# A change to a kernel

A Trainium2 kernel in raw Bass. Each change is traced through the code before it is run; then its result is given, and at the end why.

## The inputs

From the reference program:

~~~python
D_MODEL = 1024
BATCH = 1
SEQ = 512
DEPTH = 2
CHUNK = 64
N_META = 16
HEAD_DIM = 64
N_Q_HEADS = D_MODEL // HEAD_DIM
N_KV_HEADS = N_Q_HEADS // 4
GROUP = N_Q_HEADS // N_KV_HEADS
WINDOW = 128
WINDOW_CHUNKS = WINDOW // CHUNK
CONV_CH = D_MODEL
CONV_K = 31
D_FF = ((8 * D_MODEL // 3 + 127) // 128) * 128
Q_W = N_Q_HEADS * HEAD_DIM
KV_W = N_KV_HEADS * HEAD_DIM
P_IN = 2 * CONV_CH + Q_W + 2 * KV_W + 2 * D_MODEL
EPS = 1e-6
NEG = -1e30
kernel_name = "hybrid_conformer_swa_sink_meta"
_drawn_inputs = setup_inputs
def setup_inputs(seed: int = 0) -> dict:
    key = jax.random.key(seed)
    ks = jax.random.split(key, 24)
    nrm = lambda k, shape, s: jax.random.normal(k, shape, jnp.float32) * s
    gain = lambda k, shape: 1.0 + nrm(k, shape, 0.05)
    return {
        "x": nrm(ks[0], (BATCH, SEQ, D_MODEL), 1.0),
        "meta_tokens": nrm(ks[1], (N_META, D_MODEL), 1.0),
        "ffn1_norm": gain(ks[2], (DEPTH, D_MODEL)),
        "ffn1_w_in": nrm(ks[3], (DEPTH, D_MODEL, 2 * D_FF), D_MODEL ** -0.5),
        "ffn1_w_out": nrm(ks[4], (DEPTH, D_FF, D_MODEL), D_FF ** -0.5),
        "mix_norm": gain(ks[5], (DEPTH, D_MODEL)),
        "w_in": nrm(ks[6], (DEPTH, D_MODEL, P_IN), D_MODEL ** -0.5),
        "gate_bias": nrm(ks[7], (DEPTH, 2 * D_MODEL), 0.02),
        "conv_w": nrm(ks[8], (DEPTH, CONV_K, CONV_CH), CONV_K ** -0.5),
        "conv_b": nrm(ks[9], (DEPTH, CONV_CH), 0.02),
        "conv_ln_g": gain(ks[10], (DEPTH, CONV_CH)),
        "conv_ln_b": nrm(ks[11], (DEPTH, CONV_CH), 0.02),
        "conv_w_out": nrm(ks[12], (DEPTH, CONV_CH, D_MODEL), CONV_CH ** -0.5),
        "q_norm": gain(ks[13], (DEPTH, HEAD_DIM)),
        "k_norm": gain(ks[14], (DEPTH, HEAD_DIM)),
        "attn_sinks": nrm(ks[15], (DEPTH, N_Q_HEADS), 0.5),
        "attn_w_out": nrm(ks[16], (DEPTH, Q_W, D_MODEL), Q_W ** -0.5),
        "w_out": nrm(ks[17], (DEPTH, D_MODEL, D_MODEL), D_MODEL ** -0.5),
        "ffn2_norm": gain(ks[18], (DEPTH, D_MODEL)),
        "ffn2_w_in": nrm(ks[19], (DEPTH, D_MODEL, 2 * D_FF), D_MODEL ** -0.5),
        "ffn2_w_out": nrm(ks[20], (DEPTH, D_FF, D_MODEL), D_FF ** -0.5),
    }
def setup_inputs(seed=0):
    import zlib
    import numpy as np
    out = dict(_drawn_inputs(seed))
    spreads = {}
    factors = {'gate_bias': 8.0,
     'conv_b': 3.191,
     'conv_ln_b': 6.589,
     'q_norm': 8.0,
     'k_norm': 8.0,
     'attn_sinks': 8.0}
    for name, (base, spread) in spreads.items():
        noise = np.random.default_rng([zlib.crc32(name.encode()), seed]).standard_normal(out[name].shape)
        drawn = base * np.exp(spread * noise) if base else spread * noise
        out[name] = __import__('jax').numpy.asarray(drawn.astype(out[name].dtype))
    for name, factor in factors.items():
        out[name] = (out[name] * factor).astype(out[name].dtype)
    return out
~~~

## The kernel

This version passes the check below. Parts that the changes do not touch are left out, as marked.

~~~python
from contextlib import ExitStack
import concourse.bass as bass
from concourse import mybir
F32, F32R = mybir.dt.float32, mybir.dt.float32r
ACT = mybir.ActivationFunctionType
ALU = mybir.AluOpType
AX = mybir.AxisListType
P = 128
DEPTH, D, SEQ, META = 2, 1024, 512, 16
CHUNK, HD, CONV_K = 64, 64, 31
FF = 2816
NT = META + SEQ
NH = NT // 2
LAST = DEPTH - 1
KD, KF = D // P, FF // P
KB = KF // 2
NQ, NKV = D // HD, D // HD // 4
GROUPS = NKV
NCH = SEQ // CHUNK
PAD = CHUNK - META
WIN = 2 * CHUNK
# ... lines 22 to 28 left out
R_FFN1, R_MIX, R_FFN2, R_CB, R_LG, R_LB, R_GA, R_GB, R_CW = range(9)
ROWS = R_CW + CONV_K
TB_GATE, TB_CONV = R_GA * DEPTH, R_CW * DEPTH
A, B, GA, GB = "a", "b", "ga", "gb"
# ... lines 33 to 36 left out
    [(GA, 4), (GB, 4), (GA, 5), (GB, 5), (GA, 6), (GB, 6), (GA, 7), (GB, 7)],
]
CONSTS = 4
PAR, PAR_SINK = 16 * 10, 16 * 2
PRE = 2
GB_N = 11
TAPS = (9, 8, 7, 6, 7, 8, 3, 7, 4, 5, 8)
LATE = 9
U_SLOTS = 4
LN_SUMS = 2 * KD - 1
B_IN1, B_OUT1, B_MIX = 0, 2 * KF, 2 * KF + 2 * KD
B_ATT = B_MIX + GROUPS * GB_N
B_CONV, B_MO = B_ATT + KD, B_ATT + 2 * KD
B_IN2 = B_MO + KD
B_OUT2 = B_IN2 + 2 * KF
NBLK = B_OUT2 + 2 * KD
T_IN1, T_OUT1, T_MIX = 0, 2 * KF, 2 * KF + KD
T_ATT = T_MIX + GROUPS * GB_N
T_CONV, T_MO = T_ATT + KD, T_ATT + 2 * KD
T_IN2 = T_MO + KD
T_OUT2 = T_IN2 + 2 * KF
NOUT = T_OUT2 + KD
NPOS = 1 + NCH
SB = 3
NBAT = NPOS // SB
WK = WIN + META
# ... lines 63 to 84 left out
def build(nc, x, meta_tokens, ffn1_norm, ffn1_w_in, ffn1_w_out, mix_norm, w_in, gate_bias, conv_w,
# ... lines 86 to 89 left out
    with ctx:
        def sb(name, shape, dt=F32, at=ctx):
            return at.enter_context(nc.sbuf_tensor(name, shape, dt))
        def sem(name):
            return ctx.enter_context(nc.semaphore(name))
        resid = sb("resid", [P, KD, NT])
        xh, xl = sb("xh", [P, KD, NT], F32R), sb("xl", [P, KD, NT], F32R)
# ... lines 97 to 100 left out
        ident, ones = sb("ident", [P, P]), sb("ones", [P, P])
        prm = sb("prm", [P, KD, DEPTH * ROWS])
        lp = sb("lp", [P, KD, ROWS])
        gnext = sb("gnext", [P, KD])
        qk = sb("qk", [HD, 4])
        gkq = sb("gkq", [HD, DEPTH])
        lgkq = sb("lgkq", [HD, 1])
        sink = sb("sink", [P, DEPTH, GROUPS, 2])
        lsink = sb("lsink", [P, GROUPS, 2])
        qstd = sb("qstd", [P, NPOS, 2])
        qrms, nqrms = sb("qrms", [P, NPOS, 2]), sb("nqrms", [P, NPOS, 2])
        smax, negm = sb("smax", [P, SB, 2]), sb("negm", [P, SB, 2])
        sdif, sexp = sb("sdif", [P, SB, 2]), sb("sexp", [P, SB, 2])
        psum, rden = sb("psum", [P, SB, 2]), sb("rden", [P, SB, 2])
        eps1, eps64, halves = sb("eps1", [P, 1]), sb("eps64", [P, 1]), sb("halves", [P, 2])
# ... lines 116 to 127 stand in the diff
        cv = sb("cv", [P, KD, NT], at=mix)
        ub = sb("ub", [P, U_SLOTS, CONV_K - 1 + NT], at=mix)
        kvp = sb("kvp", [P, PAD + NT], at=mix)
        kn = sb("kn", [P, 2, PAD + NT], at=mix)
        qb = sb("qb", [P, NT, 2], at=mix)
        vw = sb("vw", [P, NCH, HD], at=mix)
        vm = sb("vm", [MB, P], at=mix)
        pw = sb("pw", [P, 2, PW], at=mix)
        pt = sb("pt", [P, 2, P], at=mix)
        ptm = sb("ptm", [MB, P], at=mix)
        gates_at = ExitStack()
        ga, gb = sb("ga", [P, KD, NT], at=gates_at), sb("gb", [P, KD, NT], at=gates_at)
# ... lines 140 to 148 stand in the diff
        po = ctx.enter_context(nc.psum_tensor("po", [P, 4, 512], F32))
        pstat = ctx.enter_context(nc.psum_tensor("pstat", [P, 2, 512], F32))
        ptr = ctx.enter_context(nc.psum_tensor("ptr", [P, 512], F32))
        pov = ctx.enter_context(nc.psum_tensor("pov", [P, 512], F32))
        qss = pov[:, 0:2 * NPOS].rearrange("p (n h) -> p n h", h=2)
        sflat = pstat[:, :, :].rearrange("p b n -> p (b n)")
        scr = pstat[:, :, 0:SB * WK].rearrange("p b (r k) -> p b r k", k=WK)
        def score_col(i, h):
            return (2 * i + h) // SB * 512 + (2 * i + h) % SB * WK
        def s_win(i):
            a, step = score_col(i, 0), score_col(i, 1) + META - score_col(i, 0)
            return sflat[:, a:a + 2 * step].rearrange("p (h n) -> p h n", h=2)[:, :, 0:WIN]
        def drops(l, which):
            return l == LAST and which == 2
        def first(post):
            return META if post else 0
        def bank(ps, post):
            return ps[:, 0:1, 0:SEQ] if post else ps[:, 0:2, 0:NH]
        def slot(s, post=False):
            return bank(po[:, 2 * s:2 * s + 2, :], post)
        def cols(ap, post=False):
# ... lines 170 to 178 left out
        raw_in = [sem("raw_in0"), sem("raw_in1")]
        hi_done = sem("hi_done")
# ... lines 181 to 187 stand in the diff
        x_hi, x_sq, x_lo = sem("x_hi"), sem("x_sq"), sem("x_lo")
        acc_done = sem("acc_done")
        stat_ready, std_ready, rms_ready = sem("stat_ready"), sem("std_ready"), sem("rms_ready")
        silu_done, sr_done = sem("silu_done"), sem("sr_done")
        h_hi, h_lo = sem("h_hi"), sem("h_lo")
        lay = sem("lay")
        qsq_ready, ksq_ready = sem("qsq_ready"), sem("ksq_ready")
        qk_stat = sem("qk_stat")
        qstd_ready, kstd_ready, v_ready = sem("qstd_ready"), sem("kstd_ready"), sem("v_ready")
        qrms_ready, krms_ready, kn_ready = sem("qrms_ready"), sem("krms_ready"), sem("kn_ready")
        kn_dup = sem("kn_dup")
        tanh_done, u_ready = sem("tanh_done"), sem("u_ready")
        s_ready, mask_done, m_ready = sem("s_ready"), sem("mask_done"), sem("m_ready")
        max_step, neg_step = sem("max_step"), sem("neg_step")
        exp_done, p_ready = sem("exp_done"), sem("p_ready")
        tr_ready, pt_ready, pv_done = sem("tr_ready"), sem("pt_ready"), sem("pv_done")
        o_hi, o_lo = sem("o_hi"), sem("o_lo")
        conv_step = sem("conv_step")
        den_step, lay0 = sem("den_step"), sem("lay0")
# ... lines 207 to 210 left out
        fin_tr, fin_cp, fin_out = sem("fin_tr"), sem("fin_cp"), sem("fin_out")
# ... lines 212 to 214 left out
        def tile(l, n):
            return l * NOUT + n
        def norm(l, which):
            return l * 3 + which
        def lead(l):
            return 1 if l == LAST else 0
        def place(l, g, pos):
            if l == LAST:
                return l * GROUPS * NPOS + g * (NPOS - 1) + pos - 1
            return (l * GROUPS + g) * NPOS + pos
        def o_from(l, b):
            return tok0(max(b * SB, lead(l)))
        def short(l, g, i):
# ... lines 228 to 236 stand in the diff
                    sp.dma_start(dst, src).then_inc(raw_in[s], 16)
            def square(l, n, s, w, col, layer=None):
                src = rows(w)
# ... lines 240 to 247 left out
            def ffn_loads(l, n_in, n_out, w_i, w_o, start):
                with sp.Fori(start, KF) as t:
                    ffn_pair(l, l, n_in, w_i, t)
                src = rows(w_o)
                with sp.Fori(0, KD) as m:
                    for s in range(2):
                        load_block(l, n_out + 2 * m + s, s, [
                            (raw[:, s, a:b, :],
                             src[:, bass.ds(l, 1), s * KB + a:s * KB + b, bass.ds(m * P, P)]
# ... lines 257 to 262 stand in the diff
                for g in range(GROUPS):
                    for i in range(GB_N):
                        n = B_MIX + g * GB_N + i
# ... lines 266 to 278 left out
                        if i == 7:
                            sp.wait_ge(kn_ready, l * GROUPS + g + 1)
                            sp.dma_start(kn[HD:P, 1, PAD:], kn[0:HD, 0, PAD:]).then_inc(kn_dup, 16)
                for n0, w in ((B_ATT, attn_w_out), (B_CONV, conv_w_out), (B_MO, w_out)):
                    with sp.Fori(0, KD // 2) as i:
                        for s in range(2):
                            square(l, n0 + 2 * i + s, s, w, i * 2 * P + s * P)
# ... lines 286 to 295 stand in the diff
            nc.gpsimd.memset(ident[:, :], 0.0).then_inc(const_done, 1)
            nc.gpsimd.memset(ones[:, :], 1.0).then_inc(const_done, 1)
            nc.gpsimd.memset(eps1[:, :], EPS).then_inc(const_done, 1)
            pool.wait_ge(const_done, 3)
            nc.gpsimd.affine_select(out=ident[:, :], in_=ident[:, :], compare_op=ALU.not_equal, fill=1.0,
# ... lines 301 to 305 left out
            for l in range(DEPTH):
                for n0, count, k in ((B_IN1, 2 * KF, KD), (B_OUT1, 2 * KD, KB),
                                     (B_MIX, B_IN2 - B_MIX, KD),
                                     (B_IN2, 2 * KF, KD), (B_OUT2, 2 * KD, KB)):
                    with pool.Fori(0, count // 2) as i:
                        for s in range(2):
                            lo(l, n0 + 2 * i + s, s, k)
# ... lines 313 to 330 stand in the diff
                act.wait_ge(blk_used, pair * 2 + s + 1)
                func(wh[:, s, 0:k, :], raw[:, s, 0:k, :], ACT.Copy).then_inc(hi_done, 1)
            def x_parts(l, which, m, s, gain):
                act.wait_ge(acc_done, norm(l, which) * (KD + 2) + m + 1)
                t = first(drops(l, which))
                xm = resid[:, bass.ds(m, 1), t:].rearrange("p k n -> p (k n)")
                func(xh[:, bass.ds(m, 1), t:].rearrange("p k n -> p (k n)"), xm, ACT.Identity,
                     scale=gain).then_inc(x_hi, 1)
                func(sq_of(which)[:, s, t:], xm, ACT.Square).then_inc(x_sq, 1)
# ... lines 340 to 350 left out
            def ffn_in(l, half, f, n_in, t_in, which, nxt):
                a = first(drops(l, which))
                def step(t, begins, last):
                    def hi_s(s):
                        hi(l, nxt[0] // 2 if last else half + t + 1, s, nxt[1] if last else KD)
                    if begins:
                        std(l, which)
                    hi_s(0)
                    act.wait_ge(out_taken, tile(l, t_in) + 2 * t + 3)
                    func(t0[:, a:], t0[:, a:], ACT.Silu).then_inc(silu_done, 1)
                    hi_s(1)
                    act.wait_ge(out_taken, tile(l, t_in) + 2 * t + 4)
                    func(hh[:, bass.ds(t, 1), a:].rearrange("p k n -> p (k n)"), t1[:, a:], ACT.Copy)\
                        .then_inc(h_hi, 1)
                step(0, True, False)
                with act.Fori(1, KF - 1) as t:
                    step(t, False, False)
                step(KF - 1, False, True)
            def resid_out(l, half, t_out, which, row, nxt):
                lw, ww = (l, which) if which < 3 else (l + 1, 0)
                def step(i, last):
                    for j in range(2):
                        m = 2 * i + j
                        for s in range(2):
                            if last and j:
                                if nxt:
                                    hi(l, nxt[0] // 2, s, nxt[1])
# ... lines 378 to 396 stand in the diff
                if i == (lead(l) if b == 0 else 0):
                    act.wait_ge(m_ready, (l * GROUPS + g) * NBAT + b + 1)
                for h in range(2):
                    scale, bias = qrms[:, b * SB + i, h:h + 1], negm[:, i, h:h + 1]
                    at = (2 * i + h) * WK
                    func(pw[:, (b + 1) % 2, at:at + WK], sflat[:, score_col(i, h):score_col(i, h) + WK],
                         ACT.Exp, scale=scale, bias=bias, accum_out=psum[:, i, h:h + 1])
                if i == SB - 1:
                    func(sexp[:, :, :], sdif[:, :, :], ACT.Exp).then_inc(exp_done, 1)
# ... lines 406 to 417 left out
            def take_o(l, g, b):
                act.wait_ge(pv_done, place(l, g, (b + 1) * SB) + 1)
                dst, src = o_view(ah[:, 2 * g:2 * g + 2, :], l, b)
# ... lines 421 to 429 left out
            def fill_tanh(l, g, i):
# ... lines 431 to 433 left out
                act.wait_ge(out_taken, tile(l, T_MIX) + g * GB_N + i + 3)
                if kind == B:
                    func(t1[:, :], t1[:, :], ACT.Tanh, scale=0.5).then_inc(tanh_done, 1)
                else:
                    buf, row = (ga, R_GA) if kind == GA else (gb, R_GB)
                    a = first(l == LAST)
                    func(buf[:, j, a:], buf[:, j, a:], ACT.Tanh, scale=0.5,
                         bias=lp[:, j, row:row + 1])
            def square_q(l, g, j):
                act.wait_ge(out_taken, tile(l, T_MIX) + g * GB_N + j + 3)
# ... lines 444 to 452 stand in the diff
                for g in range(GROUPS):
                    def h(i):
                        n = B_MIX + g * GB_N + i + 2
                        hi(l, n // 2, n % 2, KD)
# ... lines 457 to 527 left out
                for k in range(KD):
                    act.wait_ge(ln_y, l * KD + k + 1)
                    func(cv[:, k, a:], cv[:, k, a:], ACT.Silu, scale=lp[:, k, R_LG:R_LG + 1],
                         bias=lp[:, k, R_LB:R_LB + 1]).then_inc(ln_silu, 1)
                    act.wait_ge(ln_silu, l * KD + k + 1)
                    func(xh[:, k, a:], cv[:, k, a:], ACT.Copy).then_inc(ln_hi, 1)
                    if k in (2, 6):
                        block_hi(B_ATT + (7 if k == 2 else 8))
                block_hi(B_ATT + 9)
                for m in range(KD):
# ... lines 538 to 553 stand in the diff
            def products(l, n, s, out_slot, kt, mh_, ml_, begin=True, last=True, before=None, mid=None,
                         k0=0, done=True, post=False):
                pe.wait_ge(lo_done, blk(l, n) + 3)
                for k in range(k0, kt):
                    if before:
                        before(k)
                    if mid and k == (kt - 2 if before else kt // 2):
                        mid()
                    for w, v, end in ((wh, mh_, False), (wh, ml_, False), (wl, mh_, True)):
                        for h, t, width in pieces(post):
                            ins = mm(po[:, 2 * out_slot + h, 0:width], w[:, s, k, :],
                                     v[:, k, t:t + width],
                                     start=begin and k == 0 and w is wh and v is mh_,
                                     stop=last and k == kt - 1 and end, skip_group_check=True)
                if done:
                    ins.then_inc(blk_used, 1)
            def free(l, t):
                pe.wait_ge(out_taken, tile(l, t) + 1)
            def stat(l, which):
                acc = acc_m if which == 2 else acc_f[:, :]
                pe.wait_ge(acc_done, (norm(l, which) + 1) * (KD + 2))
                for h, t, width in pieces(drops(l, which)):
                    ins = mm(pstat[:, h, 0:width], ones[:, :], acc[:, t:t + width], start=True, stop=True)
                ins.then_inc(stat_ready, 1)
            def x_tile(l, which):
                return lambda k: pe.wait_ge(x_lo, norm(l, which) * KD + k + 1)
            def ffn_in(l, n_in, t_in, which):
# ... lines 581 to 596 stand in the diff
                            if begins and j == 0:
                                pe.wait_ge(h_lo, (l * 2 + f) * KF + KB * (s + 1))
# ... lines 599 to 628 stand in the diff
                for pos in range(lead(l), NPOS):
                    mm(qss[:, pos, :], qsq[:, tok0(pos):tok0(pos) + CHUNK, :].rearrange("p n j -> p (n j)"),
                       halves[:, :], start=True, stop=True)
# ... lines 632 to 697 left out
            def mixer_in(l):
                for g in range(GROUPS):
                    T = lambda pos, gg=g: turn(l, gg, pos)
                    V = lambda pos, gg=g: mix_values(l, gg, pos)
                    S = lambda b, gg=g: scores(l, gg, b)
# ... lines 703 to 723 left out
            def attn_out_start(l):
                g = GROUPS - 1
                V = lambda pos: mix_values(l, g, pos)
                T = lambda pos: turn(l, g, pos)
                for m in range(2):
                    free(l, T_ATT + m)
                    products(l, B_ATT + m, m, m, KD - 2, ah, al, last=False, done=False, post=l == LAST,
                             mid=(lambda: (V(6), T(7))) if m == 0 else (lambda: V(8)))
# ... lines 732 to 737 left out
            for l in range(DEPTH):
# ... lines 739 to 743 left out
                def ln_sum(count, done):
                    pe.wait_ge(ln_acc, l * LN_SUMS + count)
                    for h, t, width in pieces(post):
                        ins = mm(pstat[:, h, 0:width], ones[:, :], acc_m[:, t:t + width],
                                 start=True, stop=True)
                    ins.then_inc(done, 1)
                ln_sum(KD - 1, ln_mu)
                for m in range(2, KD):
                    free(l, T_ATT + m)
                    products(l, B_ATT + m, m % 2, m % 2, KD, ah, al, post=post,
                             mid=(lambda: ln_sum(LN_SUMS, ln_var)) if m == 4 else None)
                for m in range(KD):
                    free(l, T_CONV + m)
                    products(l, B_CONV + m, m % 2, m % 2, KD, xh, xl, post=post,
                             before=(lambda k: pe.wait_ge(ln_lo, l * KD + k + 1)) if m == 0 else None)
                for m in range(KD):
                    free(l, T_MO + m)
                    products(l, B_MO + m, m % 2, m % 2, KD, mh, ml, post=post,
# ... lines 762 to 776 stand in the diff
            flat = lambda ap: ap.rearrange("p k n -> p (k n)")
            def at(ap, m, t=0):
                return flat(ap[:, bass.ds(m, 1), t:])
            for h in range(2):
# ... lines 781 to 794 stand in the diff
                t = first(drops(l, which))
                dve.wait_ge(x_hi, n * KD + m + 1)
                stt(at(xl, m, t), at(resid, m, t), gain, at(xh, m, t).bitcast(F32),
                    ALU.mult, ALU.subtract).then_inc(x_lo, 1)
                dve.wait_ge(x_sq, n * KD + m + 1)
                dve.wait_ge(acc_done, n * (KD + 2) + m + 2)
# ... lines 801 to 815 stand in the diff
                dve.wait_ge(std_ready, norm(l, which) + 1)
                t = first(drops(l, which))
                nc.vector.reciprocal(rms[:, t:], t0[:, t:]).then_inc(rms_ready, 1)
            def ffn_in(l, f, n_in, t_in, which):
                rms_of(l, which)
                post = drops(l, which)
                a = first(post)
                def step(t):
                    n = (l * 2 + f) * KF + t
                    dve.wait_ge(rms_ready, norm(l, which) + 1)
                    ready(l, n_in + 2 * t)
                    tt(cols(t0[:, :], post), slot(0, post), cols(rms[:, :], post), ALU.mult).then_inc(out_taken, 1)
                    dve.wait_ge(silu_done, n + 1)
                    tt(t0[:, a:], t0[:, a:], rms[:, a:], ALU.mult).then_inc(sr_done, 1)
                    ready(l, n_in + 2 * t + 1)
                    dve.wait_ge(sr_done, n + 1)
# ... lines 832 to 838 stand in the diff
                acc = acc_m if ww == 2 else acc_f[:, :]
                post = l == LAST and which > 1
                if lw < DEPTH:
                    nc.vector.memset(acc, 0.0).then_inc(acc_done, 2)
                with dve.Fori(0, KD // 2) as i:
                    for s in range(2):
                        m = 2 * i + s
                        ready(l, n_out + per * m + per - 1)
                        stt(cols(at(resid, m), post), slot(s, post), 0.5, cols(at(resid, m), post), ALU.mult, ALU.add)\
                            .then_inc(out_taken, 1)
                        if lw == DEPTH:
                            continue
                        gain = gnext[:, bass.ds(m, 1)] if row is None else flat(
                            lp[:, bass.ds(m, 1), row:row + 1])
                        x_lo_part(lw, ww, m, s, gain)
# ... lines 854 to 921 left out
            def norm_p(l, g, b):
                n = (l * GROUPS + g) * NBAT + b
                dve.wait_ge(exp_done, n + 1)
                tt(rden[:, :, :], psum[:, :, :], sexp[:, :, :], ALU.add).then_inc(den_step, 1)
# ... lines 926 to 933 left out
            def o_lo_part(l, g, b):
                dve.wait_ge(o_hi, (l * GROUPS + g) * NBAT + b + 1)
                a, z = o_from(l, b), tok0(b * SB + SB - 1) + CHUNK
                src = pov[:, 0:384].rearrange("p (j n) -> p j n", j=2)[:, :, 0:z - a]
# ... lines 938 to 961 stand in the diff
                nc.vector.memset(kvp[:, 0:PAD], 0.0)
                nc.vector.memset(kn[:, :, 0:PAD], 0.0)
                nc.vector.memset(kn[HD:P, 0, PAD:], 0.0)
                nc.vector.memset(kn[0:HD, 1, PAD:], 0.0)
                nc.vector.memset(vm[:, :], 0.0)
                rms_of(l, 1)
                dve.wait_ge(rms_ready, norm(l, 1) + 1)
# ... lines 969 to 1049 left out
                for m in range(KD):
# ... lines 1051 to 1053 left out
                    stt(cols(t1[:, :], post), cols(ga[:, m, :], post), 1.0, slot(m % 2, post), ALU.add, ALU.mult)\
                        .then_inc(out_taken, 1)
                    dve.wait_ge(out_taken, tile(l, T_CONV) + m + 3)
                    tt(t1[:, a:], t1[:, a:], gb[:, m, a:], ALU.add).then_inc(mg_sum, 1)
                    dve.wait_ge(mg_hi, l * KD + m + 1)
                    tt(ml[:, m, a:], t1[:, a:], mh[:, m, a:].bitcast(F32), ALU.subtract).then_inc(mg_lo, 1)
# ... lines 1060 to 1069 stand in the diff
def kernel(**inputs):
    import numpy as np
    import concourse.bacc as bacc
# ... lines 1073 to 1083 left out
~~~

## The check

Each version is built for the chip and then run in the instruction-level simulator with its race detector on. The run must end, and the outputs must be finite and agree with the reference within bounds. A version can fail by a data race, a semaphore race, a deadlock, NaN or inf, wrong values, a read of memory that it has not written, or a refusal by the build. The simulator fills memory that was never written with NaN and refuses most reads of bytes that still belong to an earlier tile.

## Change 1, to the kernel above

~~~diff
--- before.py
+++ after.py
@@ -116,12 +116,16 @@
         load = ExitStack()
         xin = sb("xin", [P, 4, D], at=load)
         xmeta = sb("xmeta", [META, D], at=load)
-        prow = sb("prow", [DEPTH * ROWS, D], at=load)
-        qkrow = sb("qkrow", [4, HD], at=load)
+        g8 = sb("g8", [KD, P], at=load)
         load.close()
         ffn = ExitStack()
         hh, hl = sb("hh", [P, KF, NT], F32R, ffn), sb("hl", [P, KF, NT], F32R, ffn)
         acc_f, sq_f = sb("acc_f", [P, NT], at=ffn), sb("sq_f", [P, 2, NT], at=ffn)
+        rows_at = ExitStack()
+        prow = sb("prow", [DEPTH * ROWS, D], at=rows_at)
+        qkrow = sb("qkrow", [4, HD], at=rows_at)
+        rows_at.close()
+        yout = sb("yout", [P, KD, SEQ], at=ffn)
         ffn.close()
         mix = ExitStack()
         ah, al = sb("ah", [P, KD, NT], F32R, mix), sb("al", [P, KD, NT], F32R, mix)
@@ -140,9 +144,6 @@
         gates_at.close()
         mh, ml = sb("mh", [P, KD, NT], F32R, mix), sb("ml", [P, KD, NT], F32R, mix)
         mix.close()
-        done = ExitStack()
-        yout = sb("yout", [P, 4, D], at=done)
-        done.close()
         pflat = pw[:, :, :].rearrange("p s n -> p (s n)")
         acc_m, sq_m = pflat[:, 0:NT], pflat[:, NT:3 * NT].rearrange("p (s n) -> p s n", s=2)
         qsq = pflat[:, 0:2 * NT].rearrange("p (n j) -> p n j", j=2)
@@ -181,7 +182,9 @@
         lo_done = sem("lo_done")
         blk_used = sem("blk_used")
         out_taken = sem("out_taken")
-        pre_in = sem("pre_in")
+        gain_in, meta_in = sem("gain_in"), sem("meta_in")
+        pre_in = [sem("pre_in0"), sem("pre_in1")]
+        par_tr, par_cp = sem("par_tr"), sem("par_cp")
         par_in, sink_in = sem("par_in"), sem("sink_in")
         const_done, halves_done = sem("const_done"), sem("halves_done")
         pre_tr, pre_cp = sem("pre_tr"), sem("pre_cp")
@@ -228,9 +231,10 @@
             return l == LAST and (i < 2 or i > 2 and FILL[g][i - 3][0] in (GA, GB))
         @block.sync
         def _(sp):
-            for i in range(4):
-                sp.dma_start(xin[:, i, :], x[0, i * P:(i + 1) * P, :]).then_inc(pre_in, 16)
-            sp.dma_start(xmeta[:, :], meta_tokens).then_inc(pre_in, 16)
+            for c in range(2):
+                for i in range(4):
+                    at = slice(c * D // 2, (c + 1) * D // 2)
+                    sp.dma_start(xin[:, i, at], x[0, i * P:(i + 1) * P, at]).then_inc(pre_in[c], 16)
             def load_block(l, n, s, halves):
                 sp.wait_ge(lo_done, blk(l, n) + 1)
                 for dst, src in halves:
@@ -257,6 +261,18 @@
                              .rearrange("p l k n -> p (l k) n"))
                             for a, b in ((0, 6), (6, KB))])
             ffn_pair(0, 0, B_IN1, ffn1_w_in, 0)
+            for row, src in ((R_FFN1, ffn1_norm), (R_MIX, mix_norm), (R_FFN2, ffn2_norm),
+                             (R_CB, conv_b), (R_LG, conv_ln_g), (R_LB, conv_ln_b)):
+                sp.dma_start(prow[row * DEPTH:(row + 1) * DEPTH, :], src).then_inc(par_in, 16)
+            sp.dma_start(prow[TB_GATE:TB_CONV, :], gate_bias.rearrange("l (a n) -> (l a) n", a=2))\
+                .then_inc(par_in, 16)
+            sp.dma_start(prow[TB_CONV:, :], conv_w.rearrange("l k n -> (l k) n")).then_inc(par_in, 16)
+            sp.dma_start(qkrow[0:DEPTH, :], q_norm).then_inc(par_in, 16)
+            sp.dma_start(qkrow[DEPTH:, :], k_norm).then_inc(par_in, 16)
+            for j in range(2):
+                src = attn_sinks.rearrange("l (g j h) -> j l g h", j=2, h=2)[j:j + 1, :, :, :]
+                sp.dma_start(sink[j::2, :, :, :], src.to_broadcast([HD, DEPTH, GROUPS, 2]))\
+                    .then_inc(sink_in, 16)
             for l in range(DEPTH):
                 ffn_loads(l, B_IN1, B_OUT1, ffn1_w_in, ffn1_w_out, 1)
                 src = rows(w_in)
@@ -286,10 +302,11 @@
                 ffn_loads(l, B_IN2, B_OUT2, ffn2_w_in, ffn2_w_out, 0)
                 if l < LAST:
                     ffn_pair(l + 1, l + 1, B_IN1, ffn1_w_in, 0)
-            for i in range(4):
-                sp.wait_ge(fin_cp, i + 1)
-                sp.dma_start(out[0, i * P:(i + 1) * P, :], yout[:, i, :]).then_inc(fin_out, 16)
-            sp.wait_ge(fin_out, 64)
+            for m in range(KD):
+                sp.wait_ge(fin_cp, m + 1)
+                sp.dma_start(out[0, :, m * P:(m + 1) * P].rearrange("(i p) n -> p i n", p=P),
+                             yout[:, m, :].rearrange("p (i n) -> p i n", n=P)).then_inc(fin_out, 16)
+            sp.wait_ge(fin_out, 16 * KD)
         @block.gpsimd
         def _(pool):
             nc.gpsimd.memset(eps64[:, :], HD * EPS).then_inc(lo_done, 2)
@@ -313,18 +330,8 @@
         @block.scalar
         def _(act):
             func = nc.scalar.activation
-            for row, src in ((R_FFN1, ffn1_norm), (R_MIX, mix_norm), (R_FFN2, ffn2_norm),
-                             (R_CB, conv_b), (R_LG, conv_ln_g), (R_LB, conv_ln_b)):
-                act.dma_start(prow[row * DEPTH:(row + 1) * DEPTH, :], src).then_inc(par_in, 16)
-            act.dma_start(prow[TB_GATE:TB_CONV, :], gate_bias.rearrange("l (a n) -> (l a) n", a=2))\
-                .then_inc(par_in, 16)
-            act.dma_start(prow[TB_CONV:, :], conv_w.rearrange("l k n -> (l k) n")).then_inc(par_in, 16)
-            act.dma_start(qkrow[0:DEPTH, :], q_norm).then_inc(par_in, 16)
-            act.dma_start(qkrow[DEPTH:, :], k_norm).then_inc(par_in, 16)
-            for j in range(2):
-                src = attn_sinks.rearrange("l (g j h) -> j l g h", j=2, h=2)[j:j + 1, :, :, :]
-                act.dma_start(sink[j::2, :, :, :], src.to_broadcast([HD, DEPTH, GROUPS, 2]))\
-                    .then_inc(sink_in, 16)
+            act.dma_start(g8[:, :], ffn1_norm[0:1, :].rearrange("l (k n) -> (l k) n", n=P)).then_inc(gain_in, 16)
+            act.dma_start(xmeta[:, :], meta_tokens).then_inc(meta_in, 16)
             def hi(l, half, s, k):
                 pair = l * (NBLK // 2) + half
                 act.wait_ge(raw_in[s], pair * 32 + 32)
@@ -378,19 +385,24 @@
                             else:
                                 hi(l, half + m + 1, s, KB)
                         x_out(m, j)
+                        if lw == DEPTH and m:
+                            fin(m - 1)
+                def fin(m):
+                    act.wait_ge(fin_tr, m + 1)
+                    func(yout[:, m, :], pstat[:, m % 2, :], ACT.Copy).then_inc(fin_cp, 1)
                 def x_out(m, j):
                     if lw == DEPTH:
                         return
                     act.wait_ge(out_taken, tile(l, t_out) + m + 3)
                     x_parts(lw, ww, m, j, gain_of(row, m))
-                return step, x_out
+                return step, x_out, fin
             act.wait_ge(const_done, CONSTS)
             func(negm[:, 0, 0:1], eps1[:, :], ACT.Copy).then_inc(pt_ready, 1)
             for m in range(KD):
                 act.wait_ge(pre_cp, PRE + m + 1)
-                x_parts(0, 0, m, m % 2, prm[:, m, R_FFN1 * DEPTH:R_FFN1 * DEPTH + 1])
-                if m < 2:
-                    hi(0, 0, m, KD)
+                x_parts(0, 0, m, m % 2, gnext[:, m:m + 1])
+                if m in (2, 3):
+                    hi(0, 0, m - 2, KD)
             def attn_exp(l, g, b, i):
                 if b == 0 and i < lead(l):
                     return
@@ -444,9 +456,9 @@
                 a = first(l == LAST)
                 func(qsq[:, a:, j], qb[:, a:, j], ACT.Square).then_inc(qsq_ready, 1)
             for l in range(DEPTH):
+                ffn_in(l, B_IN1 // 2, 0, B_IN1, T_IN1, 0, (B_OUT1, KB))
                 act.wait_ge(lay, l + 1)
-                ffn_in(l, B_IN1 // 2, 0, B_IN1, T_IN1, 0, (B_OUT1, KB))
-                step, _ = resid_out(l, B_OUT1 // 2, T_OUT1, 1, R_MIX, (B_MIX, KD))
+                step, _, _ = resid_out(l, B_OUT1 // 2, T_OUT1, 1, R_MIX, (B_MIX, KD))
                 with act.Fori(0, KD // 2 - 1) as i:
                     step(i, False)
                 step(KD // 2 - 1, True)
@@ -538,16 +550,21 @@
                     block_hi(B_CONV + 2 + m)
                     act.wait_ge(mg_sum, l * KD + m + 1)
                     func(mh[:, m, a:], t1[:, a:], ACT.Copy).then_inc(mg_hi, 1)
-                _, x_out = resid_out(l, 0, T_MO, 2, R_FFN2, None)
+                _, x_out, _ = resid_out(l, 0, T_MO, 2, R_FFN2, None)
                 with act.Fori(0, KD // 2) as i:
                     for s in range(2):
                         hi(l, (B_MO + 2) // 2 + i, s, KD)
                         x_out(2 * i + s, s)
                 ffn_in(l, B_IN2 // 2, 1, B_IN2, T_IN2, 2, (B_OUT2, KB))
-                step, _ = resid_out(l, B_OUT2 // 2, T_OUT2, 3, None, (NBLK, KD) if l < LAST else None)
-                with act.Fori(0, KD // 2 - 1) as i:
-                    step(i, False)
+                step, _, fin = resid_out(l, B_OUT2 // 2, T_OUT2, 3, None, (NBLK, KD) if l < LAST else None)
+                if l < LAST:
+                    with act.Fori(0, KD // 2 - 1) as i:
+                        step(i, False)
+                else:
+                    for i in range(KD // 2 - 1):
+                        step(i, False)
                 step(KD // 2 - 1, True)
+            fin(KD - 1)
         @block.tensor
         def _(pe):
             mm, tr = nc.tensor.matmul, nc.tensor.transpose
@@ -581,16 +598,30 @@
                 post = drops(l, which)
                 def step(t, begins):
                     free(l, t_in + 2 * t)
-                    products(l, n_in + 2 * t, 0, 0, KD, xh, xl, before=x_tile(l, which) if begins else None,
-                             mid=(lambda: stat(l, which)) if begins else None, post=post)
+                    if begins and norm(l, which) == 0:
+                        products(l, n_in + 2 * t, 0, 0, KD, xh, xl, before=x_begin)
+                        stat(l, which)
+                    else:
+                        products(l, n_in + 2 * t, 0, 0, KD, xh, xl, before=x_tile(l, which) if begins else None,
+                                 mid=(lambda: stat(l, which)) if begins else None, post=post)
                     free(l, t_in + 2 * t + 1)
                     products(l, n_in + 2 * t + 1, 1, 1, KD, xh, xl, post=post)
                 step(0, True)
+                if norm(l, which) == 0:
+                    turn_params()
                 with pe.Fori(1, KF) as t:
                     step(t, False)
+            def fin(m):
+                pe.wait_ge(out_taken, tile(LAST, T_OUT2) + m + 3)
+                if m >= 2:
+                    pe.wait_ge(fin_cp, m - 1)
+                for i in range(4):
+                    ins = tr(pstat[:, m % 2, i * P:(i + 1) * P],
+                             resid[:, m, META + i * P:META + (i + 1) * P], ident[:, :])
+                ins.then_inc(fin_tr, 1)
             def ffn_out(l, f, n_out, t_out):
                 post = drops(l, 2 * f)
-                def step(i, begins):
+                def step(i, begins, ends=False):
                     for j in range(2):
                         free(l, t_out + 2 * i + j)
                         for s in range(2):
@@ -599,30 +630,49 @@
                             products(l, n_out + 4 * i + 2 * j + s, s, j, KB,
                                      hh[:, s * KB:(s + 1) * KB, :], hl[:, s * KB:(s + 1) * KB, :],
                                      begin=s == 0, last=s == 1, post=post)
+                        if ends and 2 * i + j:
+                            fin(2 * i + j - 1)
+                if post:
+                    for i in range(KD // 2):
+                        step(i, i == 0, True)
+                    fin(KD - 1)
+                    return
                 step(0, True)
                 with pe.Fori(1, KD // 2) as i:
                     step(i, False)
             pe.wait_ge(const_done, CONSTS)
-            pe.wait_ge(halves_done, 4)
             tr(ptr[:, 0:P], ident[:, :], ident[:, :]).then_inc(blk_used, 2)
             mm(ptr[:, 0:1], ident[:, :], ones[:, 0:1], start=True, stop=True).then_inc(pv_done, 1)
-            pe.wait_ge(par_in, PAR)
-            nr = DEPTH * ROWS
+            pe.wait_ge(gain_in, 16)
+            tr(pov[:, 0:KD], g8[:, :], ident[0:KD, 0:KD])
+            pe.wait_ge(meta_in, 16)
             for k in range(KD):
-                tr(pstat[:, k // 4, (k % 4) * nr:(k % 4 + 1) * nr], prow[:, k * P:(k + 1) * P],
-                   ident[0:nr, 0:nr])
-            tr(pov[0:HD, 0:2 * DEPTH], qkrow[:, :], ident[0:4, 0:4]).then_inc(pre_tr, 1)
-            pe.wait_ge(pre_in, 80)
-            for k in range(KD):
-                s = k % 2
+                ins = tr(pov[:, (k + 1) * META:(k + 2) * META], xmeta[:, k * P:(k + 1) * P], ident[0:META, 0:META])
+            ins.then_inc(pre_tr, 1)
+            def x_turn(k):
+                pe.wait_ge(pre_in[k // 4], 64)
                 if k >= 2:
                     pe.wait_ge(pre_cp, PRE + k - 1)
                 for i in range(4):
-                    tr(po[:, 2 * s, i * P:(i + 1) * P], xin[:, i, k * P:(k + 1) * P], ident[:, :])
-                tr(po[:, 2 * s + 1, 0:META], xmeta[:, k * P:(k + 1) * P],
-                   ident[0:META, 0:META]).then_inc(pre_tr, 1)
-            pe.wait_ge(pre_cp, PRE + KD)
+                    ins = tr(pstat[:, k % 2, i * P:(i + 1) * P], xin[:, i, k * P:(k + 1) * P], ident[:, :])
+                ins.then_inc(pre_tr, 1)
+            def x_begin(k):
+                if k + 2 < KD:
+                    x_turn(k + 2)
+                pe.wait_ge(x_lo, k + 1)
+                if k == KD - 1:
+                    pe.wait_ge(pre_cp, PRE + KD)
+            def turn_params():
+                pe.wait_ge(par_in, PAR)
+                nr = DEPTH * ROWS
+                for k in range(KD):
+                    dst = ptr[:, k * nr:(k + 1) * nr] if k < 6 else pov[:, (k - 6) * nr:(k - 5) * nr]
+                    tr(dst, prow[:, k * P:(k + 1) * P], ident[0:nr, 0:nr])
+                tr(pov[0:HD, 2 * nr:2 * nr + 2 * DEPTH], qkrow[:, :], ident[0:4, 0:4]).then_inc(par_tr, 1)
+            x_turn(0)
+            x_turn(1)
             def head_stats(l, g):
+                pe.wait_ge(halves_done, 4)
                 pe.wait_ge(ksq_ready, l * GROUPS + g + 1)
                 pe.wait_ge(qsq_ready, 2 * (l * GROUPS + g) + 2)
                 pe.wait_ge(o_lo, (l * GROUPS + g) * NBAT + 1)
@@ -762,15 +812,6 @@
                              before=(lambda k: pe.wait_ge(mg_lo, l * KD + k + 1)) if m == 0 else None)
                 ffn_in(l, B_IN2, T_IN2, 2)
                 ffn_out(l, 1, B_OUT2, T_OUT2)
-            pe.wait_ge(out_taken, DEPTH * NOUT + 2)
-            for i in range(4):
-                s = i % 2
-                if i >= 2:
-                    pe.wait_ge(fin_cp, i - 1)
-                for k in range(KD):
-                    ins = tr(po[:, 2 * s + k // 4, (k % 4) * P:(k % 4 + 1) * P],
-                             resid[:, k, META + i * P:META + (i + 1) * P], ident[:, :])
-                ins.then_inc(fin_tr, 1)
         @block.vector
         def _(dve):
             tt, ts, stt = nc.vector.tensor_tensor, nc.vector.tensor_scalar, nc.vector.scalar_tensor_tensor
@@ -781,14 +822,13 @@
                 for half in range(2):
                     nc.vector.memset(halves[h * HD:(h + 1) * HD, half:half + 1], float(h == half))\
                         .then_inc(halves_done, 1)
+            nc.vector.memset(acc_f[:, :], 0.0).then_inc(acc_done, 2)
+            nc.vector.memset(sdif[:, :, :], 0.0).then_inc(out_taken, 2)
+            nc.vector.memset(smax[:, :, :], 0.0).then_inc(o_lo, 1)
             dve.wait_ge(pre_tr, 1)
-            nc.vector.tensor_copy(prm[:, :, :].rearrange("p (a k) r -> p a k r", a=2),
-                                  pstat[:, :, 0:4 * DEPTH * ROWS].rearrange("p a (k r) -> p a k r", k=4))\
-                .then_inc(pre_cp, 1)
-            nc.vector.tensor_copy(qk[:, :], pov[0:HD, 0:4]).then_inc(pre_cp, 1)
-            dve.wait_ge(pre_cp, 2)
-            tt(gkq[:, :], qk[:, 0:DEPTH], qk[:, DEPTH:], ALU.mult)
-            nc.vector.memset(acc_f[:, :], 0.0).then_inc(acc_done, 2)
+            nc.vector.tensor_copy(gnext[:, :], pov[:, 0:KD]).then_inc(pre_cp, 1)
+            nc.vector.tensor_copy(resid[:, :, 0:META], pov[:, META:(KD + 1) * META]
+                                  .rearrange("p (k n) -> p k n", n=META)).then_inc(pre_cp, 1)
             def x_lo_part(l, which, m, s, gain):
                 n = norm(l, which)
                 sq, acc = (sq_m, acc_m) if which == 2 else (sq_f[:, :, :], acc_f[:, :])
@@ -801,15 +841,38 @@
                 tt(acc[:, t:], acc[:, t:], sq[:, s, t:], ALU.add).then_inc(acc_done, 1)
             for k in range(KD + 1):
                 if k < KD:
-                    s = k % 2
                     dve.wait_ge(pre_tr, 2 + k)
-                    nc.vector.tensor_copy(resid[:, k, META:], po[:, 2 * s, 0:512])
-                    nc.vector.tensor_copy(resid[:, k, 0:META], po[:, 2 * s + 1, 0:META]).then_inc(pre_cp, 1)
-                if k == KD - 1:
-                    nc.vector.memset(sdif[:, :, :], 0.0).then_inc(out_taken, 2)
+                    nc.vector.tensor_copy(resid[:, k, META:], pstat[:, k % 2, :]).then_inc(pre_cp, 1)
                 if k:
-                    x_lo_part(0, 0, k - 1, (k - 1) % 2, prm[:, k - 1, R_FFN1 * DEPTH:R_FFN1 * DEPTH + 1])
-            nc.vector.memset(smax[:, :, :], 0.0).then_inc(o_lo, 1)
+                    x_lo_part(0, 0, k - 1, (k - 1) % 2, gnext[:, k - 1:k])
+            def take_params():
+                dve.wait_ge(par_tr, 1)
+                nr = DEPTH * ROWS
+                nc.vector.tensor_copy(prm[:, 0:6, :], ptr[:, 0:6 * nr].rearrange("p (k r) -> p k r", k=6))
+                nc.vector.tensor_copy(prm[:, 6:8, :], pov[:, 0:2 * nr].rearrange("p (k r) -> p k r", k=2))
+                nc.vector.tensor_copy(qk[:, :], pov[0:HD, 2 * nr:2 * nr + 4]).then_inc(par_cp, 1)
+                dve.wait_ge(par_cp, 1)
+                tt(gkq[:, :], qk[:, 0:DEPTH], qk[:, DEPTH:], ALU.mult).then_inc(par_cp, 1)
+                dve.wait_ge(par_cp, 2)
+            def layer_params(l):
+                dve.wait_ge(x_sq, norm(l, 0) * KD + KD)
+                dve.wait_ge(x_lo, norm(l, 0) * KD + KD)
+                single = prm[:, :, 0:TB_GATE].rearrange("p k (r l) -> p k r l", l=DEPTH)
+                nc.vector.tensor_copy(lp[:, :, 0:R_GA],
+                                      single[:, :, :, bass.ds(l, 1)].rearrange("p k r o -> p k (r o)"))
+                nc.vector.tensor_copy(lp[:, :, R_GA:R_CW], prm[:, :, bass.ds(l * 2 + TB_GATE, 2)])
+                nc.vector.tensor_copy(lp[:, :, R_CW:], prm[:, :, bass.ds(l * CONV_K + TB_CONV, CONV_K)])
+                if l < LAST:
+                    nc.vector.tensor_copy(gnext[:, :], prm[:, :, bass.ds(l + R_FFN1 * DEPTH + 1, 1)].rearrange(
+                        "p k o -> p (k o)"))
+                nc.vector.tensor_copy(lgkq[:, :], gkq[:, bass.ds(l, 1)])
+                dve.wait_ge(sink_in, PAR_SINK)
+                nc.vector.tensor_copy(lsink[:, :, :], sink[:, bass.ds(l, 1), :, :].rearrange(
+                    "p l g h -> p (l g) h")).then_inc(lay0, 1)
+                dve.wait_ge(lay0, l + 1)
+                ts(lsink[:, :, :], lsink[:, :, :], -1.0, None, ALU.mult)
+                ts(lp[:, :, R_GA:R_GB + 1], lp[:, :, R_GA:R_GB + 1], 0.5, None, ALU.mult).then_inc(lay, 1)
+                dve.wait_ge(lay, l + 1)
             def ready(l, n):
                 dve.wait_ge(blk_used, blk(l, n) + 3)
             def rms_of(l, which):
@@ -832,7 +895,12 @@
                     tt(cols(t1[:, :], post), slot(1, post), cols(t0[:, :], post), ALU.mult).then_inc(out_taken, 1)
                     dve.wait_ge(h_hi, n + 1)
                     tt(at(hl, t, a), t1[:, a:], at(hh, t, a).bitcast(F32), ALU.subtract).then_inc(h_lo, 1)
-                with dve.Fori(0, KF) as t:
+                step(0)
+                if which == 0:
+                    if l == 0:
+                        take_params()
+                    layer_params(l)
+                with dve.Fori(1, KF) as t:
                     step(t)
             def resid_out(l, n_out, per, t_out, which, row):
                 lw, ww = (l, which) if which < 3 else (l + 1, 0)
@@ -938,24 +1006,6 @@
                 js = slice(2 * g, 2 * g + 2)
                 tt(al[:, js, a:z], src, ah[:, js, a:z].bitcast(F32), ALU.subtract).then_inc(o_lo, 1)
             for l in range(DEPTH):
-                dve.wait_ge(x_sq, norm(l, 0) * KD + KD)
-                dve.wait_ge(x_lo, norm(l, 0) * KD + KD)
-                single = prm[:, :, 0:TB_GATE].rearrange("p k (r l) -> p k r l", l=DEPTH)
-                nc.vector.tensor_copy(lp[:, :, 0:R_GA],
-                                      single[:, :, :, bass.ds(l, 1)].rearrange("p k r o -> p k (r o)"))
-                nc.vector.tensor_copy(lp[:, :, R_GA:R_CW], prm[:, :, bass.ds(l * 2 + TB_GATE, 2)])
-                nc.vector.tensor_copy(lp[:, :, R_CW:], prm[:, :, bass.ds(l * CONV_K + TB_CONV, CONV_K)])
-                if l < LAST:
-                    nc.vector.tensor_copy(gnext[:, :], prm[:, :, bass.ds(l + R_FFN1 * DEPTH + 1, 1)].rearrange(
-                        "p k o -> p (k o)"))
-                nc.vector.tensor_copy(lgkq[:, :], gkq[:, bass.ds(l, 1)])
-                dve.wait_ge(sink_in, PAR_SINK)
-                nc.vector.tensor_copy(lsink[:, :, :], sink[:, bass.ds(l, 1), :, :].rearrange(
-                    "p l g h -> p (l g) h")).then_inc(lay0, 1)
-                dve.wait_ge(lay0, l + 1)
-                ts(lsink[:, :, :], lsink[:, :, :], -1.0, None, ALU.mult)
-                ts(lp[:, :, R_GA:R_GB + 1], lp[:, :, R_GA:R_GB + 1], 0.5, None, ALU.mult).then_inc(lay, 1)
-                dve.wait_ge(lay, l + 1)
                 ffn_in(l, 0, B_IN1, T_IN1, 0)
                 resid_out(l, B_OUT1, 2, T_OUT1, 1, R_MIX)
                 nc.vector.memset(ub[:, :, 0:CONV_K - 1], 0.0)
@@ -1060,10 +1110,6 @@
                 resid_out(l, B_MO, 1, T_MO, 2, R_FFN2)
                 ffn_in(l, 1, B_IN2, T_IN2, 2)
                 resid_out(l, B_OUT2, 2, T_OUT2, 3, None)
-            for i in range(4):
-                dve.wait_ge(fin_tr, i + 1)
-                nc.vector.tensor_copy(yout[:, i, :].rearrange("p (a n) -> p a n", a=2),
-                                      po[:, 2 * (i % 2):2 * (i % 2) + 2, :]).then_inc(fin_cp, 1)
 _INS = ["x", "meta_tokens", "ffn1_norm", "ffn1_w_in", "ffn1_w_out", "mix_norm", "w_in", "gate_bias",
         "conv_w", "conv_b", "conv_ln_g", "conv_ln_b", "conv_w_out", "q_norm", "k_norm", "attn_sinks",
         "attn_w_out", "w_out", "ffn2_norm", "ffn2_w_in", "ffn2_w_out"]
~~~

### Trace

1. Hunks in order.
 - SBUF: `g8` joins `load`. `prow` and `qkrow` move behind `sq_f`. `yout` becomes [P, KD, SEQ] at that same offset.
 - Semaphores: `gain_in`, `meta_in`, `pre_in[0..1]`, `par_tr` and `par_cp` are added.
 - sync: x arrives in two column halves. Parameter and sink DMAs move here behind the first `ffn_pair`. The output leaves as 8 column blocks.
 - scalar: DMAs for `g8` and `xmeta`. The prologue scale comes from `gnext`, and `hi` moves from `m < 2` to `m in (2, 3)`. `wait_ge(lay)` moves behind `ffn_in`. `fin` copies `pstat` to `yout`.
 - tensor: `x_turn` into `pstat[:, k % 2]`, interleaved through `x_begin`. `turn_params` uses `ptr` and `pov`. `fin` transposes per m.
 - vector: `gnext` and the meta columns come from `pov`. The x copy comes from `pstat`. `take_params` and `layer_params` follow step 0 of `ffn_in`.

2. SBUF space. The ffn area is 46464*2 + 2112 + 4224 + 16384 = 115648 bytes. The mix area, with PW at least 6*144 = 864 columns per slot, is 33792 + 16896 + 8928 + 2304 + 4608 + 4224 + 2048 + 512 + 6912 + 1024 + 512 + 33792 = 115552. The peak therefore grows by at most 96 bytes. For the base, `resid`, `xh`, `xl` take 50688; raw/wh/wl, if [P,2,11,P] each, 33792; three [P,NT] tiles 6336; `ident` and `ones` 1024; `prm` and `lp` 3840; small tiles about 600. That makes 96280, and 211928 in total, against about 208 KiB. Part of the base stands in left-out lines, but the printed total leaves about 1 KB.

3. Overlays. `xin`, `xmeta`, `g8` end at 16384 + 4096 + 512 = 20992, inside `hh` (0 to 46464). `hh[0]` is written only after `out_taken` for product 1, and PE has read all of `xin` before that product. `prow` starts at 99264, past `sq_f`, so the early `acc_f` and `sq_f` writes miss it.

4. Are the first transposes legal and ordered? `g8` [8,128] with `ident[0:KD, 0:KD]` fills `pov[:, 0:8]`. Meta fills `pov[:, 16:144]`, and the last one increments `pre_tr` to 1. Vector waits `pre_tr >= 1`, copies `gnext` (`pre_cp` 1) and the meta columns (`pre_cp` 2). PE completes matmuls in program order, so one increment covers all nine.

5. PE prologue by hand. `x_turn(0)`: `pre_in[0] >= 64`, which is all four DMAs of half 0; `pre_tr` = 2. `x_turn(1)`: k is below 2, so no `pre_cp` wait; `pre_tr` = 3. No further x turn is made in the prologue. The rest come from `x_begin(k)`, which calls `x_turn(k + 2)`.

6. Where does `x_begin(0)` run? `ffn_in` step 0 calls `free`, then `products(..., before=x_begin)`. `free(0, 0)` needs `out_taken >= 1`, and the `sdif` memset gives 2. Then the first line of `products` is `pe.wait_ge(lo_done, blk(l, n) + 3)`, before the loop `for k in range(k0, kt): if before: before(k)`. With block 0 the value is 3: `load_block` waits `blk + 1`, and slots 0 and 1 start on the initial 2 from the `eps64` memset. So PE stands at `lo_done >= 3` with `pre_tr` = 3.

7. What brings `lo_done` to 3? Pool's first `lo(0, B_IN1, 0, KD)`, the low part of block 0. Its body is in left-out lines. It forms a remainder against `wh`, and `wh` slot 0 is written only by `hi`, whose increment is `hi_done`. No printed line supplies another high part.

8. When does scalar run `hi(0, 0, 0, KD)`? The prologue loop is `act.wait_ge(pre_cp, PRE + m + 1)`, `x_parts`, then `if m in (2, 3): hi(0, 0, m - 2, KD)`.
 - m = 0: needs `pre_cp >= 3`.
 - m = 1: needs `pre_cp >= 4`.
 - m = 2: needs `pre_cp >= 5`, and only behind this does the first `hi` stand.

9. Who gives `pre_cp` = 5? Vector: 1 and 2 from step 4, k = 0 on `pre_tr >= 2` gives 3, k = 1 on `pre_tr >= 3` gives 4. It then runs `x_lo_part` for m = 0, which needs `x_hi >= 1`, `x_sq >= 1` and `acc_done >= 2`; all arrive. For k = 2 it does `dve.wait_ge(pre_tr, 4)`. The fourth `pre_tr` increment is in `x_turn(2)`, inside `x_begin(0)`.

10. The ring closes: PE at `lo_done >= 3` waits for Pool; Pool waits for the high part of block 0; scalar at `pre_cp >= 5` waits for vector; vector at `pre_tr >= 4` waits for PE's `x_turn(2)`, which lies behind PE's own wait. Could a spare start value break it? `lo_done` starts with 2, `blk_used` with 2; neither supplies the missing one. Could the left-out lines before layer 0's `ffn_in` call `x_turn`? It is a new function, and the diff shows every added line; its only calls are for 0, 1 and in `x_begin`. The old code had `if m < 2: hi(0, 0, m, KD)` and made all eight turns before any `products`, so neither order could block there.

11. Remaining places, in brief. `stat` overwrites `pstat` after `x_begin(7)` waits `pre_cp >= 10`. `acc_done` reaches 2 + 8 = 10, as `stat` wants. `turn_params` packs 6*80 = 480 columns in `ptr` and 160 + 4 in `pov`; both fit 512 and vector's slices agree. `layer_params` rewrites `gnext` only after `x_sq` and `x_lo` reach 8.

12. The ending: `fin(m)` waits the resid update `out_taken` at m + 3 and, from m = 2, `fin_cp >= m - 1`, so bank m % 2 is free. Scalar issues `fin(0)` to `fin(6)` in the steps for m = 1 to 7, then `fin(7)`; PE gives the same order. These are never reached.

13. Weighing. The space margin is thin but positive. The cycle of steps 6 to 9 depends on no timing: it is met on every schedule, before the first weight product. The forecast is a hang at the very start, with PE, Pool, scalar and vector waiting in a ring.

Verdict before the run: it deadlocks (chance of passing: 3 in 100).

### Result

The version deadlocked.

~~~text
DeadlockException: Deadlock detected!
simulate(): machine quiescent with 8 timeline(s) still parked — deadlock:
  Core 0: PE waits for PL, PL waits for ACT, ACT waits for DVE, DVE waits for PE.
  The program has branches, so an instruction said to be still to come may never run.
  Core 0: PE is stuck at I-3151 (EventSemaphore, just before kernel.py:657): lo_done (Sem103) is 2 and must be >= 3. PL I-905 (TensorTensor, kernel.py:321) would add 1, but PL is stuck at it; 19 more instructions would add to it.
  Core 0: PL is stuck at I-905 (TensorTensor, kernel.py:321): hi_done (Sem102) is 0 and must be >= 1. ACT I-1085 (Activation, kernel.py:339) would add 1, but comes 4 instructions after I-1080, where ACT is stuck; 187 more instructions would add to it.
  Core 0: ACT is stuck at I-1080 (EventSemaphore, just before kernel.py:344): pre_cp (Sem117) is 4 and must be >= 5. DVE I-13065 (TensorCopy, kernel.py:845) would add 1, but DVE is stuck at it; 5 more instructions would add to it.
  Core 0: DVE is stuck at I-13065 (TensorCopy, kernel.py:845): pre_tr (Sem116) is 3 and must be >= 4. PE I-3155 (Matmult, kernel.py:657) would add 1, but comes 4 instructions after I-3151, where PE is stuck; 5 more instructions would add to it.
  Core 0: SP is stuck at I-15741 (FusedRegOps, just before kernel.py:241): lo_done (Sem103) is 2 and must be >= 3. PL I-905 (TensorTensor, kernel.py:321) would add 1, but PL is stuck at it; 19 more instructions would add to it.
~~~

## Trying a fix

Steps 6 to 10 found this ring. The message adds SP, also parked at `lo_done` 2 of 3. Block 0's `hi` must run while `pre_cp` is at most 4, what `x_turn(0)` and `x_turn(1)` yield; `m in (1, 2)` supplies that and leaves PE's interleaving alone.

~~~diff
--- before.py
+++ after.py
@@ -402,6 +402,6 @@
                 act.wait_ge(pre_cp, PRE + m + 1)
                 x_parts(0, 0, m, m % 2, gnext[:, m:m + 1])
-                if m in (2, 3):
-                    hi(0, 0, m - 2, KD)
+                if m in (1, 2):
+                    hi(0, 0, m - 1, KD)
             def attn_exp(l, g, b, i):
                 if b == 0 and i < lead(l):
~~~

Scalar makes block 0's high part at `pre_cp` 4, so `lo_done` reaches 3 and `x_turn(2)` runs; its copy gives 5 and block 1 follows. Both `blk_used` waits are met by the initial 2, and later turns need only copies already due and the DMAs of x. No space or count changes. The risk lies in what the hang hid: the overlay of `prow` and `yout`, `turn_params`, and `fin`. Their printed waits look ordered, so passing is likely. Chance of passing: 86 in 100.

The patched version passed the check.

The run confirms that the ring is gone and that the later places, `turn_params` and `fin` included, pass together; the patched version was not run on a chip. It cures the fault. It gives up one place of `hi`'s delay: `x_parts` for m = 2 now follows block 0's weight wait. Issuing `x_turn(2)` before the products, with `x_begin` shifted to match, would be another place to mend.

## Why change 1 failed

The deciding rule comes from the code and the message: in one engine's order, a wait must not stand ahead of that engine's own work if the awaited increment depends on that work. Before the change, all eight turns preceded any product and `hi` ran at `m < 2`. The Trainium skill's page "Debugging Trainium Hangs" lists unsatisfiable semaphore waits as a cause of hangs, so a chip would hang too; not run.

The trace in hindsight. The forecast was right, and steps 6 to 9 decided it. Step 2 is false in "`prm` and `lp` 3840": `ROWS` is 8 + 31 = 39, so they take 2496 + 1248 = 3744 bytes, and its totals "96280" and "211928" become 96184 and 211832. Step 11 is false in "6*80 = 480 columns in `ptr` and 160 + 4 in `pov`": it is 6*78 = 468, and 156 + 4 = 160; both still fit 512. Step 7 rested on the left-out body of `lo`; the message confirms that Pool waits for `hi_done`. Part of step 2's base was a guess about left-out shapes, but the version did build and reach the simulator. The ending of step 12 is reached in the patched version, which passes.

To carry over. When prologue work is moved into a callback inside a product loop, list the waits that stand before the callback, and follow each back through every engine to see that none needs what the callback itself issues. Check this together with any increment moved later in another engine's loop, as `hi` was from m = 0 to m = 2.
